# A change to a kernel

A Trainium2 kernel in Tile for eight cores. Each change is traced through the code before it is run; then its result is given, and at the end why.

## The inputs

From the reference program:

~~~python
D_MODEL = 1024
BATCH = 1
SEQ = 256
DEPTH = 1
MEM_LEN = 256
NSA_HEAD_DIM = 64
NSA_WIDTH = D_MODEL // 2
NSA_HEADS = NSA_WIDTH // NSA_HEAD_DIM
NSA_KV_GROUPS = 2
NSA_Q_PER_KV = NSA_HEADS // NSA_KV_GROUPS
CMP_BLOCK = 32
CMP_STRIDE = 16
CMP_HIDDEN = 2 * NSA_HEAD_DIM
SLC_BLOCK = 64
SLC_TOPN = 16
SLC_QBLOCK = 64
WIN = 512
WIN_QBLOCK = 128
FORCE_SCORE = 1e4
HG_DK = 128
HG_DV = HG_DK
HG_HEADS = (D_MODEL - NSA_WIDTH) // HG_DK
HG_CHUNK = 64
XA_HEADS = 4
XA_HEAD_DIM = D_MODEL // XA_HEADS
PEER_HEADS = 8
PEER_NKEYS = 128
PEER_N_EXPERTS = PEER_NKEYS * PEER_NKEYS
PEER_DKEY = 128
PEER_TOPK = 16
PEER_TOKEN_BLOCK = 128
IN_SPLITS = (NSA_WIDTH,) + (NSA_KV_GROUPS * NSA_HEAD_DIM,) * 6 + (NSA_HEADS * 3,) + (HG_HEADS * HG_DK, HG_HEADS * HG_DK, HG_HEADS * HG_DV, HG_HEADS * HG_DV)
IN_COLS = sum(IN_SPLITS)
LN_EPS = 1e-5
NEG_INF = -1e30
DEEPNORM_ALPHA = (2.0 * DEPTH) ** 0.25
DEEPNORM_BETA = (8.0 * DEPTH) ** -0.25
_drawn_inputs = setup_float32
def setup_float32(seed: int = 0) -> dict:
    key = jax.random.key(0)
    ks = jax.random.split(key, 18)
    def nrm(k, shape, scale):
        return jax.random.normal(k, shape, jnp.float32) * scale
    D = D_MODEL
    return {
        'x': nrm(ks[0], (BATCH, SEQ, D), 1.0),
        'mem': nrm(ks[1], (BATCH, MEM_LEN, D), 1.0),
        'w_in': nrm(ks[2], (DEPTH, D, IN_COLS), D ** -0.5),
        'cmp_pos': nrm(ks[3], (DEPTH, 2, CMP_BLOCK, NSA_HEAD_DIM), 0.1),
        'cmp_w1': nrm(ks[4], (DEPTH, 2, CMP_BLOCK * NSA_HEAD_DIM, CMP_HIDDEN), (CMP_BLOCK * NSA_HEAD_DIM) ** -0.5),
        'cmp_w2': nrm(ks[5], (DEPTH, 2, CMP_HIDDEN, NSA_HEAD_DIM), CMP_HIDDEN ** -0.5),
        'hgrn_lb_logits': nrm(ks[6], (DEPTH + 1, HG_HEADS, HG_DK), 0.5),
        'hgrn_norm_w': 1.0 + nrm(ks[7], (DEPTH, HG_HEADS, HG_DV), 0.02),
        'w_out': nrm(ks[8], (DEPTH, D, D), D ** -0.5 * DEEPNORM_BETA),
        'xa_wq': nrm(ks[9], (DEPTH, D, D), D ** -0.5),
        'xa_wkv': nrm(ks[10], (DEPTH, D, 2 * D), D ** -0.5),
        'xa_wo': nrm(ks[11], (DEPTH, D, D), D ** -0.5 * DEEPNORM_BETA),
        'peer_wq': nrm(ks[12], (DEPTH, D, PEER_HEADS * PEER_DKEY), D ** -0.5),
        'peer_subkeys': nrm(ks[13], (DEPTH, PEER_HEADS, 2, PEER_NKEYS, PEER_DKEY // 2), (PEER_DKEY // 2) ** -0.5),
        'peer_down': nrm(ks[14], (DEPTH, PEER_N_EXPERTS, D), D ** -0.5),
        'peer_up': nrm(ks[15], (DEPTH, PEER_N_EXPERTS, D), DEEPNORM_BETA),
        'ln_g': 1.0 + nrm(ks[16], (DEPTH, 3, D), 0.02),
        'ln_b': nrm(ks[17], (DEPTH, 3, D), 0.02),
    }
def setup_float32(seed=0):
    import zlib
    import numpy as np
    out = dict(_drawn_inputs(seed))
    spreads = {}
    factors = {'hgrn_norm_w': 3.239}
    for name, (base, spread) in spreads.items():
        noise = np.random.default_rng([zlib.crc32(name.encode()), seed]).standard_normal(out[name].shape)
        drawn = base * np.exp(spread * noise) if base else spread * noise
        out[name] = jnp.asarray(drawn.astype(out[name].dtype))
    for name, factor in factors.items():
        out[name] = (out[name] * factor).astype(out[name].dtype)
    return out
def setup_inputs():
    return {k: jnp.asarray(v).astype(jnp.bfloat16) for k, v in setup_float32(0).items()}
~~~

## The kernel

This version passes the check below. Parts that the changes do not touch are left out, as marked.

~~~python
import numpy as np
import concourse.bass as bass
import concourse.tile as tile
from concourse import mybir
from concourse.kernels.custom_comms.mesh import (
    tile_mesh_allgather_device,
    tile_mesh_alltoall_device,
)
AX = ("core_a", "core_b", "hbm")
F32 = mybir.dt.float32
BF = mybir.dt.bfloat16
U32 = mybir.dt.uint32
ACT = mybir.ActivationFunctionType
OP = mybir.AluOpType
XX = mybir.AxisListType.X
GROUPS = [list(range(8))]
ALPHA = 2.0 ** 0.25
EPS = 1e-5
NEG = -1e30
DBG = []
def input_shard_spec():
    return {
        "cmp_pos": (None, "core_b", None, None),
        "cmp_w1": (None, "core_b", None, "hbm"),
        "cmp_w2": (None, "core_b", "hbm", None),
        "peer_down": (None, AX, None),
        "peer_up": (None, AX, None),
    }
def _bf16(a):
    import ml_dtypes
    return np.ascontiguousarray(a).astype(ml_dtypes.bfloat16)
def _consts():
# ... lines 33 to 44 left out
    for L in range(1, 8):
        B = 1 << L
# ... lines 47 to 51 left out
    cf = np.zeros((8, 128, 24), np.float32)
# ... lines 53 to 65 left out
def kernel(tc, ins, outs):
    nc = tc.nc
    V, A, T, G = nc.vector, nc.scalar, nc.tensor, nc.gpsimd
    def dbg(name, ap, dt=None):
        if name in DBG:
            shp = list(ap.shape)
            d = nc.dram_tensor("dbg_" + name, shp, ap.dtype)
            nc.sync.dma_start(out=d[tuple(slice(None) for _ in shp)], in_=ap)
# ... lines 74 to 81 left out
    cst = es.enter_context(tc.tile_pool(name="cst", bufs=1))
    wl = es.enter_context(tc.tile_pool(name="wl", bufs=1))
    sm = es.enter_context(tc.tile_pool(name="sm", bufs=1))
    psA = es.enter_context(tc.tile_pool(name="psA", bufs=4, space=bass.MemoryType.PSUM))
    psB = es.enter_context(tc.tile_pool(name="psB", bufs=2, space=bass.MemoryType.PSUM))
    psC = es.enter_context(tc.tile_pool(name="psC", bufs=2, space=bass.MemoryType.PSUM))
    dep = lambda a, b: tc.add_manual_dep(
        a.ins, b.ins.name, mybir.DependencyInfo(mybir.DependencyClass.Sync, mybir.DependencyReason.DATA), reason="order"
    )
    def bank(name, shape, dt=F32):
        return psA.tile(shape, dt, name=name, tag="g")
    def bankB(name, shape, dt=F32):
        return psB.tile(shape, dt, name=name, tag="b")
    def bankC(name, shape, dt=F32):
        return psC.tile(shape, dt, name=name, tag="c")
    A.preload_act_table_set("natural_log_exp_and_others")
    cb = cst.tile([128, 286], BF, name="cb")
    cf = cst.tile([128, 24], F32, name="cf")
    ones = cst.tile([128, 128], BF, name="ones")
    iota_it = cst.tile([128, 128, 8], BF, name="iota_it")
    lt = cst.tile([128, 1536], BF, name="lt")
# ... lines 103 to 105 left out
    eps = cst.tile([128, 1], F32, name="eps")
# ... lines 107 to 109 left out
    big = es.enter_context(tc.tile_pool(name="big", bufs=1))
    stg = es.enter_context(tc.tile_pool(name="stg", bufs=7))
    NDOWN, E1_, E2_, E3_ = 6, 4, 10, 12
    dT = big.tile([128, 16, 8, 128], BF, name="dT", tag="dT")
    xs_pool = tc.tile_pool(name="early", bufs=1)
# ... lines 115 to 119 left out
    xs = ep.tile([128, 2, 1024], BF, name="xs", tag="xs")
    lbl = ep.tile([128, 2], BF, name="lbl")
# ... lines 122 to 125 left out
    g4 = pid // 4
    hh = pid // 2
    wA = ep.tile([128, 8, 128], BF, name="wA")
    wC2 = ep.tile([128, 8, 2, 64], BF, name="wC2")
    wq2 = ep.tile([128, 8, 2, 64], BF, name="wq2")
    wV = ep.tile([128, 8, 131], BF, name="wV")
    w1 = ep.tile([128, 16, 64], BF, name="w1")
    w2 = ep.tile([64, 64], BF, name="w2")
    pos = ep.tile([16, 128], BF, name="pos")
    wF = ep.tile([128, 8, 128], BF, name="wF")
    wIG = ep.tile([128, 8, 256], BF, name="wIG")
    wQ = ep.tile([128, 8, 128], BF, name="wQ")
    nrm = ep.tile([128, 128], BF, name="nrm")
    mem = ep.tile([128, 2, 1024], BF, name="mem", tag="xs")
    wkv = ep.tile([128, 8, 512], BF, name="wkv")
    lnr = cst.tile([48, 128], BF, name="lnr")
    sk = cst.tile([128, 16, 64], BF, name="sk")
    w_out = wl.tile([128, 8, 1024], BF, name="w_out", tag="w_out")
    wq = wl.tile([128, 8, 256], BF, name="wq")
    wo = wl.tile([128, 2, 1024], BF, name="wo")
    pwq = wl.tile([128, 8, 1024], BF, name="pwq", tag="pwq")
    def ld(dst, col, n, src=None, eng=None):
        return (eng or nc.sync).dma_start(out=dst, in_=(w_in if src is None else src)[:, :, bass.ds(col, n)])
    ld(wF[:], hh * 128 + 1816, 128)
    nc.sync.dma_start(
        out=lbl[:], in_=ins["hgrn_lb_logits"][:, bass.ds(hh, 1), :].rearrange("l h d -> d (l h)")
    )
    ppid = nc.gpsimd.partition_id()
# ... lines 154 to 157 left out
    tt4 = tpid // 4
    ld(wC2[:, :, 0, :], (hh - g4 * 2) * 128 + g4 * 64 + 512, 64)
    nc.sync.dma_start(out=pos[:], in_=ins["cmp_pos"][0, 0].rearrange("(i two) d -> i (two d)", two=2))
    nc.sync.dma_start(out=cf[:], in_=cf_d[bass.ds(pid, 1), :, :].rearrange("o p f -> (o p) f"))
    nc.sync.dma_start(out=w1[:], in_=ins["cmp_w1"][0, 0].rearrange("(r p) c -> p r c", p=128))
    ld(wQ[:], hh * 128 + 1304, 128)
    nc.sync.dma_start(out=w2[:], in_=ins["cmp_w2"][0, 0])
    ld(wq2[:, :, 0, :], pid * 64, 64)
    ld(wA[:, :, 0:64], g4 * 64 + 768, 64)
    ld(wA[:, :, 64:128], g4 * 64 + 1024, 64)
    ld(wV[:, :, 128:131], pid * 3 + 1280, 3)
    nc.sync.dma_start(out=lt[:, 0:1024], in_=lt_d[:, 0:1024])
    ld(wIG[:, :, 0:128], hh * 128 + 2328, 128)
    nc.sync.dma_start(
        out=nrm[:], in_=ins["hgrn_norm_w"][0, bass.ds(hh, 1), :].to_broadcast([128, 128])
    )
    nc.sync.dma_start(out=lnr[0:24, :], in_=ins["ln_g"][0].rearrange("l (k p) -> (l k) p", p=128))
    nc.sync.dma_start(out=lnr[24:48, :], in_=ins["ln_b"][0].rearrange("l (k p) -> (l k) p", p=128))
    gates = {}
    gates["cs"] = ld(wIG[:, :, 128:256], hh * 128 + 2840, 128)
    ld(wV[:, :, 0:64], g4 * 64 + 896, 64)
    ld(wV[:, :, 64:128], g4 * 64 + 1152, 64)
    wosrc = ins["w_out"][0].rearrange("(k p) c -> p k c", p=128)
    for i in (2, 3, 0, 1):
        nc.sync.dma_start(out=w_out[:, 2 * i : 2 * i + 2, :], in_=wosrc[:, 2 * i : 2 * i + 2, :])
    wkvs = ins["xa_wkv"][0].rearrange("(k p) c -> p k c", p=128)
    nc.sync.dma_start(out=mem[:], in_=ins["mem"][0].rearrange("(k p) d -> p k d", p=128))
    ld(wkv[:, :, 0:256], hh * 256, 256, wkvs)
    gates["e1"] = ld(wkv[:, :, 256:512], hh * 256 + 1024, 256, wkvs)
    ld(wq[:], hh * 256, 256, ins["xa_wq"][0].rearrange("(k p) c -> p k c", p=128))
    nc.sync.dma_start(
        out=wo[:], in_=ins["xa_wo"][0].rearrange("(k p) c -> p k c", p=128)[:, bass.ds(hh * 2, 2), :]
    )
    nc.sync.dma_start(out=sk[:], in_=ins["peer_subkeys"][0].rearrange("h c n d -> n (h c) d"))
    nc.sync.dma_start(out=lt[:, 1024:1536], in_=lt_d[:, 1024:1536])
    pws = ins["peer_wq"][0].rearrange("(k p) c -> p k c", p=128)
    for i in range(4):
        l = nc.sync.dma_start(out=pwq[:, 2 * i : 2 * i + 2, :], in_=pws[:, 2 * i : 2 * i + 2, :])
        gates.setdefault("x1", l)
    dsrc = ins["peer_down"][0].rearrange("(e p) d -> p e d", p=128)
    usrc = ins["peer_up"][0].rearrange("(e p) d -> p e d", p=128)
    wz = cst.tile([128, 512], BF, name="wz")
    V.memset(wz[:], 0.0)
    V.memset(ones[:], 1.0)
    V.memset(eps[:], EPS)
    zero = ep.tile([128, 128], F32, name="zero")
    cs = ep.tile([64, 8, 32], F32, name="cs")
    cr = ep.tile([64, 8, 32], F32, name="cr")
    sndH = ep.tile([128, 8, 32], BF, name="sndH")
    sndN = ep.tile([128, 8, 32], BF, name="sndN")
    rcvH = cst.tile([128, 8, 32], BF, name="rcvH")
    rcvN = cst.tile([128, 8, 32], BF, name="rcvN")
    snd2 = ep.tile([128, 8, 8, 32], BF, name="snd2")
    rcv2 = ep.tile([128, 8, 8, 32], BF, name="rcv2")
    G.memset(cs[:], 0.0)
    G.memset(sndH[:], 0.0)
    def warm(n, cols=512):
        for _ in range(n):
            pw = bankC("warm", [128, 512])
            T.matmul(pw[:, 0:cols], lhsT=wz[:, 0:128], rhs=wz[:, 0:cols], start=True, stop=True)
    warm(4)
    xT = ep.tile([128, 8, 256], BF, name="xT", tag="xT")
    for tt in range(2):
        for kh in range(2):
            pt = bank("pt_x", [128, 4, 128], BF)
            for k in range(4):
                k_ = kh * 4 + k
                T.transpose(pt[:, k, :], xs[:, tt, k_ * 128 : (k_ + 1) * 128], ident)
            (A.copy if kh == 0 else V.tensor_copy)(xT[:, kh * 4 : kh * 4 + 4, tt * 128 : (tt + 1) * 128], pt[:])
    own = bass.ds(tth * 128, 128)
    G.tensor_copy(wC2[:, :, 1, :], wC2[:, :, 0, :])
    lb = ep.tile([128, 6], F32, name="lb")
# ... lines 230 to 232 left out
    V.reciprocal(lb[:, 1:2], lb[:, 0:1])
    V.tensor_scalar(lb[:, 2:3], lb[:, 1:2], -1.0, 1.0, OP.mult, OP.add)
    fe = ep.tile([128, 2, 128], F32, name="fe")
    l1 = ep.tile([128, 2, 128], F32, name="l1")
    l2 = ep.tile([128, 2, 128], F32, name="l2")
    lk = ep.tile([128, 2, 128], F32, name="lk")
    kk = ep.tile([128, 128], F32, name="kk")
    bb = ep.tile([128, 2, 128], F32, name="bb")
    one1 = ep.tile([128, 1], F32, name="one1")
    V.memset(one1[:], 1.0)
    def decay(u):
        A.activation(l1[:, u], fe[:, u], ACT.Ln, scale=lb[:, 1:2], bias=one1[:])
        A.activation(l2[:, u], fe[:, u], ACT.Ln, bias=one1[:])
    def mm8(out, lhsT, rhs):
        for k in range(8):
            T.matmul(out, lhsT=lhsT(k), rhs=rhs(k), start=k == 0, stop=k == 7)
    pso1 = bank("ps_f1", [128, 128])
    mm8(pso1[:], lambda k: wF[:, k, :], lambda k: xT[:, k, own])
    A.activation(fe[:, 1], pso1[:], ACT.Exp, scale=-1.0)
    V.tensor_scalar_min(fe[:, 1], fe[:, 1], 1.0e30)
# ... lines 253 to 255 left out
    pt = bank("pt_pos", [128, 16], BF)
    T.transpose(pt[:], pos[:], ident[0:16, 0:16])
    posT = ep.tile([128, 2, 8], BF, name="posT")
# ... lines 259 to 266 left out
    cbuf = ep.tile([128, 2, 16, 8], BF, name="cbuf")
# ... lines 268 to 275 left out
    qh = ep.tile([128, 128], F32, name="qh")
    A.copy(qh[:], psq[:])
    bo = bb[:, 1]
    D = ep.tile([128, 4, 128], F32, name="D")
    D2 = ep.tile([128, 3, 128], F32, name="D2")
    Ee = ep.tile([128, 7, 128], F32, name="Ee")
    sel = ep.tile([128, 7, 128], F32, name="sel")
    qk = ep.tile([128, 7, 128], BF, name="qk")
    qk0 = ep.tile([128, 3, 128], BF, name="qk0")
    eb = ep.tile([128, 128], F32, name="eb")
    def sel_part(levels, which):
        for L in levels:
            B = 1 << L
            sv = sel[:, L - 1, :].rearrange("p (n b) -> p n b", b=B)
            src = (qh if which else kk)[:].rearrange("p (n b) -> p n b", b=B)
            hf = slice(B // 2, B) if which else slice(0, B // 2)
            G.tensor_copy(sv[:, :, hf], src[:, :, hf])
    def levels_D(E, dst, lo, hi):
        for L in range(lo, hi):
            B = 1 << L
            nb = 128 // B
            bv = bo.rearrange("p (n b) -> p n b", b=B)
            Dv = dst[:, L - lo, :].rearrange("p (n b) -> p n b", b=B)
            mid = bv[:, :, B // 2 - 1 : B // 2].to_broadcast([128, nb, B // 2])
            E.tensor_tensor(Dv[:, :, 0 : B // 2], mid, bv[:, :, 0 : B // 2], OP.subtract)
            E.tensor_tensor(Dv[:, :, B // 2 : B], bv[:, :, B // 2 : B], mid, OP.subtract)
# ... lines 302 to 312 left out
    hsq = ep.tile([64, 15], F32, name="hsq")
    hx = ep.tile([64, 15], F32, name="hx")
    hg = ep.tile([64, 15], BF, name="hg")
# ... lines 316 to 326 left out
    qT = ep.tile([128, 256], BF, name="qT")
    kT = ep.tile([128, 256], BF, name="kT")
# ... lines 329 to 347 left out
    def pat_mm(levels):
        pat = bankC("pat", [128, 4, 128])
        for j, L in enumerate(levels):
            if L:
                T.matmul(pat[:, j, :], lhsT=qk[:, L - 1, :], rhs=qk[:, L - 1, :], start=True, stop=True)
            else:
                T.matmul(pat[:, j, :], lhsT=qk0[:, 1, :], rhs=qk0[:, 0, :], start=True, stop=True)
        return pat
    atT = ep.tile([128, 8, 128], BF, name="atT")
    atT2 = ep.tile([128, 4, 128], BF, name="atT2")
# ... lines 358 to 360 left out
    nm = ep.tile([128, 2, 3], F32, name="nm")
    ssum = ep.tile([128, 2, 2], F32, name="ssum")
    coef = ep.tile([128, 2, 2], F32, name="coef")
    ssc = ep.tile([128, 2], F32, name="ssc")
    coc = ep.tile([128, 2], F32, name="coc")
    pN = {
        (qt, ty): ep.tile([128, 128 * (qt + 1)], BF, name=f"pN{qt}{ty}") for qt in range(2) for ty in range(2)
    }
    pC = ep.tile([128, 2, 15], BF, name="pC")
    sps = {}
    def scores(qt, ty):
        nk = 128 * (qt + 1)
        pr = slice(64 * ty, 64 * ty + 64)
        s = sps[qt, ty] = bank("ps_s", [128, 256])
        T.matmul(s[:, 0:nk], lhsT=qT[pr, qt * 128 : (qt + 1) * 128], rhs=kT[pr, 0:nk], start=True, stop=False)
        T.matmul(s[:, nk - 128 : nk], lhsT=ident, rhs=causal, start=False, stop=True)
    def smax(qt, ty):
        nk = 128 * (qt + 1)
        s = sps[qt, ty]
        V.tensor_reduce(nm[:, qt, 1 + ty : 2 + ty], s[:, 0:nk], axis=XX, op=OP.max, negate=True)
        A.activation(
            pN[qt, ty][:], s[:, 0:nk], ACT.Exp, bias=nm[:, qt, 1 + ty : 2 + ty], accum_out=ssum[:, qt, ty : ty + 1],
        )
# ... lines 384 to 388 left out
    gex = ep.tile([128, 2, 3], F32, name="gex")
# ... lines 390 to 402 left out
    kpb = ep.tile([128, 128], BF, name="kpb")
    A.activation(kpb[:], lk[:, 0], ACT.Exp, bias=lb[:, 4:5])
    A.activation(eb[:], bo, ACT.Exp)
    iN = ep.tile([128, 2, 128], BF, name="iN")
# ... lines 407 to 412 left out
    sg = ep.tile([128, 128], F32, name="sg")
    sgg = ep.tile([128, 128], F32, name="sgg")
    A.activation(sg[:], psg[:], ACT.Exp, scale=-1.0)
    pt = bankB("pt_kp", [128, 128], BF)
    T.transpose(pt[:], kpb[:], ident)
    kpT = ep.tile([128, 128], BF, name="kpT")
# ... lines 419 to 423 left out
    ck = ep.tile([64, 32], F32, name="ck")
    V.tensor_reduce(ck[:], cr[:].rearrange("p r f -> p f r"), axis=XX, op=OP.add)
    ckb = ep.tile([64, 32], BF, name="ckb")
# ... lines 427 to 443 left out
    for qt in range(2):
        A.activation(pC[:, qt, :], sc[:, qt, :], ACT.Exp, bias=nm[:, qt, 0:1], accum_out=ssc[:, qt : qt + 1])
    pss = bankB("ps_st", [128, 128])
    T.matmul(pss[:], lhsT=kpT[:], rhs=iN[:, 0, :], start=True, stop=True)
    V.tensor_tensor(atT2[:], pat2[:], lv[:, 0:4, :], OP.mult)
    S0 = ep.tile([128, 128], BF, name="S0")
    V.tensor_scalar_mul(S0[:], pss[:], cf[:, 0:1])
    vc = ep.tile([15, 2, 64], BF, name="vc")
    V.tensor_tensor(ssc[:], ssc[:], gex[:, :, 0], OP.mult)
    V.reciprocal(coc[:], ssc[:])
    V.tensor_tensor(coc[:], coc[:], cf[:, 4:6], OP.mult)
    pso_ = bankB("ps_ho", [128, 128])
    for j, L in enumerate((4, 5, 6, 7)):
        T.matmul(pso_[:], lhsT=atT[:, L, :], rhs=iN[:, 1, :], start=j == 0, stop=False)
    for L in range(4):
        T.matmul(pso_[:], lhsT=atT2[:, L, :], rhs=iN[:, 1, :], start=False, stop=False)
    vN = ep.tile([128, 2, 2, 2, 64], BF, name="vN")
    psv = bank("ps_v", [128, 2, 128])
    for tt in range(2):
        mm8(psv[:, tt], lambda k: xT[:, k, tt * 128 : (tt + 1) * 128], lambda k: wV[:, k, 0:128])
    T.matmul(pso_[:], lhsT=qk0[:, 2, :], rhs=S0[:], start=False, stop=True)
    pTs = ep.tile([128, 6, 128], BF, name="pTs")
    A.copy(pTs[:], pTp[:])
    hs_ = ep.tile([128, 2], F32, name="hs_")
    hjunk = ep.tile([128, 128], F32, name="hjunk")
    V.tensor_scalar(sg[:], sg[:], 1.0e30, 1.0, OP.min, OP.add)
    V.tensor_tensor(sgg[:], psg[:], nrm[:], OP.mult)
    pTc = bankC("pt_c", [15, 2, 128], BF)
    for qt in range(2):
        V.tensor_scalar_mul(pC[:, qt, :], pC[:, qt, :], coc[:, qt : qt + 1])
# ... lines 474 to 480 left out
    pCs = ep.tile([15, 2, 128], BF, name="pCs")
    V.tensor_copy(pCs[:], pTc[:])
    for tt in range(2):
        (V.tensor_copy if tt else A.copy)(
            vN[:, tt], psv[:, tt].rearrange("p (y d) -> p y d", y=2).unsqueeze(2).to_broadcast([128, 2, 2, 64])
        )
    oh = ep.tile([128, 128], BF, name="oh")
    V.tensor_tensor(sgg[:], sgg[:], sg[:], OP.mult)
    V.scalar_tensor_tensor(oh[:], pso_[:], hs_[:, 1:2], sgg[:], OP.mult, OP.mult)
    pt = bank("pt_oh", [128, 128], BF)
    T.transpose(pt[:], oh[:], ident)
    A.copy(sndH[:, bass.ds(ath * 4, 4), :], pt[:].rearrange("p (s t) -> p s t", s=4))
    tile_mesh_alltoall_device(tc, rcvH[:], sndH[:], replica_groups=GROUPS, stream="hg")
    pt = bankB("pt_ln", [128, 48], BF)
    T.transpose(pt[:], lnr[:], ident[0:48, 0:48])
    lng = cst.tile([128, 6, 8, 32], F32, name="lng")
    lngs = cst.tile([128, 48], F32, name="lngs")
    V.tensor_copy(lngs[:], pt[:])
    oN = bank("ps_oN", [128, 256])
    for qt in range(2):
        q = slice(qt * 128, qt * 128 + 128)
        first = True
        for (qq, ty, kt, b) in order:
            if qq != qt:
                continue
            T.matmul(oN[:, q], lhsT=vN[:, kt, ty].rearrange("p a d -> p (a d)"), rhs=pTs[:, b, :], start=first, stop=False)
            first = False
        T.matmul(oN[:, q], lhsT=vc[:].rearrange("p a d -> p (a d)"), rhs=pCs[:, qt, :], start=False, stop=True)
    dep(
        gates["e1"],
        V.tensor_scalar_mul(sndN[:], oN[:].rearrange("p (s t) -> p s t", s=8), cf[:, 6:7]),
    )
    tile_mesh_alltoall_device(tc, rcvN[:], sndN[:], replica_groups=GROUPS, stream="nsa")
    G.tensor_copy(lng[:].rearrange("p l k t -> p (l k) t"), lngs[:].unsqueeze(2).to_broadcast([128, 48, 32]))
    xres = cst.tile([128, 8, 32], BF, name="xres")
    G.tensor_copy(xres[:], xT[:, :, bass.ds(ppid * 32, 32)])
    G.iota(iota_it[:], [[1, 128], [0, 8]], base=0, channel_multiplier=0, allow_small_or_imprecise_dtypes=True)
    G.memset(snd2[:], 0.0)
    memT = ep.tile([128, 8, 256], BF, name="memT", tag="xT")
    def mem_T(tt):
        pt = bankB("pt_m", [128, 8, 128], BF)
        for k in range(8):
            T.transpose(pt[:, k, :], mem[:, tt, k * 128 : (k + 1) * 128], ident)
        A.copy(memT[:, :, tt * 128 : (tt + 1) * 128], pt[:])
    kvk = cst.tile([128, 2, 256], BF, name="kvk")
    kvv = cst.tile([128, 2, 256], BF, name="kvv")
    def mem_k(d2):
        ps = bankC("ps_mk", [128, 256])
        for k in range(8):
            T.matmul(ps[:], lhsT=wkv[:, k, d2 * 128 : (d2 + 1) * 128], rhs=memT[:, k, :], start=k == 0, stop=k == 7)
        A.mul(kvk[:, d2, :], ps[:], 1.0 / 16)
    def mem_v(mt):
        ps = bankC("ps_mv", [128, 256])
        for k in range(8):
            T.matmul(ps[:], lhsT=memT[:, k, mt * 128 : (mt + 1) * 128], rhs=wkv[:, k, 256:512], start=k == 0, stop=k == 7)
        V.tensor_copy(kvv[:, mt, :], ps[:])
    hN = cst.tile([128, 4, 32], BF, name="hN")
    pwo = bank("ps_wo", [128, 8, 32])
    T.matmul(pwo[:].rearrange("p k t -> p (k t)"), lhsT=wz[:, 0:128], rhs=wz[:, 0:256], start=True, stop=False)
    for k in range(4):
        for ct in range(8):
            T.matmul(
                pwo[:, ct, :], lhsT=w_out[:, 4 + k, ct * 128 : ct * 128 + 128],
                rhs=rcvH[:, bass.ds(tt4 + 2 * k, 1), :].rearrange("p o t -> p (o t)"), start=False, stop=False,
            )
    mem_T(0)
    mem_T(1)
    V.tensor_tensor(hN[:], rcvN[:, 0::2], rcvN[:, 1::2], OP.add)
    for k in range(4):
        for ct in range(8):
            T.matmul(
                pwo[:, ct, :], lhsT=w_out[:, k, ct * 128 : ct * 128 + 128], rhs=hN[:, k, :], start=False, stop=k == 3 and ct == 7
            )
    skT = cst.tile([128, 8, 128], BF, name="skT")
    def sk_T():
        pt = bankB("pt_sk", [128, 8, 128], BF)
        for h in range(8):
            T.transpose(pt[:, h, :], sk[:, 2 * h : 2 * h + 2, :].rearrange("p a d -> p (a d)"), ident)
        A.copy(skT[:], pt[:])
    dl = []
    dw = []
    def down_ld(e):
        if e < 8:
            if not dw:
                dw.append(wl.tile([128, 8, 1024], BF, name="dw", tag="w_out"))
            dst = dw[0][:, e, :]
        else:
            dst = stg.tile([128, 1024], BF, name="dst", tag="dst")[:]
        dl.append((nc.sync.dma_start(out=dst, in_=dsrc[:, e, :]), dst))
    dps = {}
    def down_T(e):
        pt = dps[e] = (bankC if e % 2 else bankB)("pt_d", [128, 8, 128], BF)
        for k in range(8):
            T.transpose(pt[:, k, :], dl[e][1][:, k * 128 : (k + 1) * 128], ident)
    def down_E(e, eng=None):
        (eng or A.copy)(dT[:, e], dps.pop(e)[:])
    def layer_norm(acc, res, li, outs_, n=32, steps=False, bg=lambda: None):
        sh = [128, 8, n]
        nm_ = "_%d" % n
        y = sm.tile(sh, F32, name="ln_y", tag="ln_y" + nm_)
        yb = sm.tile([128, 8, 2, n], BF, name="ln_yb", tag="ln_yb" + nm_)
        gm = sm.tile(sh, F32, name="ln_gm", tag="ln_gm" + nm_)
        m2 = sm.tile([128, n], F32, name="ln_m2", tag="ln_m2" + nm_)
        var = sm.tile([128, n], F32, name="ln_v", tag="ln_v" + nm_)
        gw, bw = lng[:, li, :, 0:n], lng[:, 3 + li, :, 0:n]
        V.scalar_tensor_tensor(y[:], res, ALPHA, acc, OP.mult, OP.add)
        A.activation(yb[:, :, 1, :], y[:], ACT.Square)
        V.tensor_copy(yb[:, :, 0, :], y[:])
        V.tensor_tensor(y[:], y[:], gw, OP.mult)
        yield
        st = bank("ps_ln", [128, 2, n])
        for k in range(8):
            T.matmul(
                st[:].rearrange("p a t -> p (a t)"), lhsT=ones[:], rhs=yb[:, k].rearrange("p a t -> p (a t)"),
                start=k == 0, stop=k == 7,
            )
        bg()
        A.activation(m2[:], st[:, 0], ACT.Square, scale=1.0 / 1024)
        V.scalar_tensor_tensor(var[:], st[:, 1], 1.0 / 1024, m2[:], OP.mult, OP.subtract)
        V.tensor_scalar_max(var[:], var[:], 0.0)
        A.activation(var[:], var[:], ACT.Ln, bias=eps[:])
        V.scalar_tensor_tensor(
            gm[:], st[:, 0].unsqueeze(1).to_broadcast(sh), -1.0 / 1024, gw, OP.mult, OP.mult
        )
        V.tensor_tensor(y[:], y[:], gm[:], OP.add)
        A.activation(var[:], var[:], ACT.Exp, scale=-0.5)
        V.tensor_tensor(y[:], y[:], var[:].unsqueeze(1).to_broadcast(sh), OP.mult)
        yield [eng.tensor_tensor(o, y[:], bw, OP.add) for eng, o in outs_]
    def ln_now(*a, **k):
        return list(layer_norm(*a, **k))[-1]
    mem_k(0)
    x1f = cst.tile([128, 8, 32], F32, name="x1f")
    x1 = cst.tile([128, 8, 32], BF, name="x1")
    x1a = ep.tile([128, 8, 8, 32], BF, name="x1a")
    dep(gates["x1"], ln_now(pwo[:], xres[:], 0, ((V, x1[:]), (G, x1f[:])))[0])
    dbg("x1", x1[:])
    tile_mesh_allgather_device(
        tc, x1a[:].rearrange("p r k t -> p r (k t)"), x1[:].rearrange("p k t -> p (k t)"), "R p f -> S p R f",
        replica_groups=GROUPS,
    )
    mem_k(1)
    mem_v(0)
    mem_v(1)
    warm(1)
    for e in range(4):
        down_ld(e)
    qx = cst.tile([128, 2, 128], BF, name="qx")
    psx = bank("ps_xq", [128, 2, 128])
    for d2 in range(2):
        for k in range(8):
            T.matmul(
                psx[:, d2].rearrange("p (r t) -> p r t", r=4), lhsT=wq[:, k, d2 * 128 : (d2 + 1) * 128],
                rhs=x1a[:, bass.ds(tth * 4, 4), k, :], start=k == 0, stop=k == 7,
            )
    V.tensor_copy(qx[:], psx[:])
    s_ = bank("ps_xs", [128, 256])
    for d2 in range(2):
        T.matmul(s_[:], lhsT=qx[:, d2, :], rhs=kvk[:, d2, :], start=d2 == 0, stop=d2 == 1)
    xst = cst.tile([128, 4], F32, name="xst")
    V.tensor_reduce(xst[:, 0:1], s_[:], axis=XX, op=OP.max, negate=True)
    px = cst.tile([128, 256], BF, name="px")
    A.activation(px[:], s_[:], ACT.Exp, bias=xst[:, 0:1], accum_out=xst[:, 1:2])
    V.reciprocal(xst[:, 2:3], xst[:, 1:2])
    V.tensor_scalar_mul(px[:], px[:], xst[:, 2:3])
    sk_T()
    warm(3)
    pt = bank("pt_px", [128, 2, 128], BF)
    for mt in range(2):
        T.transpose(pt[:, mt, :], px[:, mt * 128 : (mt + 1) * 128], ident)
    pxT = cst.tile([128, 2, 128], BF, name="pxT")
    V.tensor_copy(pxT[:], pt[:])
    pxo = bank("ps_xo", [128, 2, 128])
    for d2 in range(2):
        for mt in range(2):
            T.matmul(
                pxo[:, d2, :], lhsT=kvv[:, mt, d2 * 128 : (d2 + 1) * 128], rhs=pxT[:, mt, :],
                start=mt == 0, stop=mt == 1,
            )
    ox = cst.tile([128, 2, 128], BF, name="ox")
    V.tensor_copy(ox[:], pxo[:])
    for half in range(2):
        ps = bankC("ps_xwo", [128, 4, 128])
        for c4 in range(4):
            ct = half * 4 + c4
            for d2 in range(2):
                T.matmul(
                    ps[:, c4, :], lhsT=wo[:, d2, ct * 128 : (ct + 1) * 128], rhs=ox[:, d2, :],
                    start=d2 == 0, stop=d2 == 1,
                )
        if half == 0:
            V.tensor_copy(snd2[:, bass.ds(vth * 4, 4), 0:4, :], ps[:].rearrange("p c (j t) -> p j c t", j=4))
        else:
            s2 = A.copy(snd2[:, bass.ds(ath * 4, 4), 4:8, :], ps[:].rearrange("p c (j t) -> p j c t", j=4))
    tile_mesh_alltoall_device(
        tc, rcv2[:].rearrange("p r c t -> p r (c t)"), snd2[:].rearrange("p r c t -> p r (c t)"), replica_groups=GROUPS
    )
    for e in range(4, 12):
        down_ld(e)
    dep(dl[4][0], s2)
    for e in range(2):
        down_T(e)
    down_E(0)
    down_E(1, V.tensor_copy)
    warm(3)
    ps = bank("ps_xa", [128, 8, 32])
    for r in range(8):
        T.matmul(
            ps[:].rearrange("p k t -> p (k t)"), lhsT=ident, rhs=rcv2[:, r].rearrange("p k t -> p (k t)"),
            start=r == 0, stop=r == 7,
        )
    x2f = cst.tile([128, 8, 32], F32, name="x2f")
    x2h = cst.tile([128, 2, 8, 32], BF, name="x2h")
    x2w = ln_now(ps[:], x1f[:], 1, ((V, x2h[:, 0]), (V, x2f[:])), bg=lambda: [down_T(e) for e in range(2, 6)])[0]
    for e in range(12, 16):
        down_ld(e)
    dep(dl[12][0], x2w)
    V.tensor_tensor(x2h[:, 1], x2f[:], x2h[:, 0], OP.subtract)
    A.preload_act_table_set("gelu_and_others")
    down_E(2)
# ... lines 700 to 702 left out
    x2a = cst.tile([128, 8, 256], BF, name="x2a")
    tile_mesh_allgather_device(
        tc, x2a[:], x2h[:, 0].rearrange("p k t -> p (k t)"), "R p f -> S p R f", replica_groups=GROUPS
    )
    ps = bank("ps_pq", [128, 8, 2, 32])
    for ct in range(8):
        for k in range(8):
            T.matmul(
                ps[:, ct], lhsT=pwq[:, k, ct * 128 : (ct + 1) * 128], rhs=x2h[:, :, k, :], start=k == 0, stop=k == 7,
            )
    down_T(6)
    down_E(6)
    down_T(7)
    down_E(7)
    qpf = cst.tile([128, 8, 32], F32, name="qpf")
    qp = cst.tile([128, 2, 8, 32], BF, name="qp")
    V.tensor_copy(qpf[:], ps[:, :, 1, :])
    V.tensor_tensor(qpf[:], qpf[:], ps[:, :, 0, :], OP.add)
    V.tensor_copy(qp[:, 0], qpf[:])
    V.tensor_tensor(qp[:, 1], qpf[:], qp[:, 0], OP.subtract)
    ga = wl.tile([128, 32, 256], BF, name="ga", tag="w_out")[:, 0:16, :]
    x2r = x2a[:].rearrange("p r (k t) -> p r k t", k=8)
    def expert_a(e):
        ps = bank("ps_a", [128, 8, 32])
        for k in range(8):
            T.matmul(ps[:], lhsT=dT[:, e, k, :], rhs=x2r[:, :, k, :], start=k == 0, stop=k == 7)
        A.activation(ga[:, e, :], ps[:].rearrange("p r t -> p (r t)"), ACT.Gelu)
    expert_a(0)
    psc = [bankC("psc", [128, 256]) for _ in range(2)]
    for h in range(8):
        u, h4 = h // 4, h % 4
        for c in range(2):
            pr = slice(64 * c, 64 * c + 64)
# ... lines 736 to 741 left out
    lp = es.enter_context(tc.tile_pool(name="late", bufs=1))
    up = lp.tile([128, 16, 1024], BF, name="up")
    ul = []
    for i in range(8):
        q, hf = slice(256 * (i // 2), 256 * (i // 2) + 256), slice(8 * (i % 2), 8 * (i % 2) + 8)
        ul.append(nc.sync.dma_start(out=up[:, hf, q], in_=usrc[:, hf, q]))
        dep(ul[i], ul[i - 2] if i >= 2 else dl[14 + i][0])
    def steps(lo, hi):
        for e in range(lo, hi):
            if e + 7 < 16:
                down_T(e + 7)
                down_E(e + 7)
            expert_a(e)
    steps(1, E1_)
    vals = lp.tile([128, 2, 2, 16], F32, name="vals")
    idx = lp.tile([128, 2, 2, 16], U32, name="idx")
    idf = lp.tile([128, 2, 2, 16], F32, name="idf")
    dif = lp.tile([128, 2, 16], F32, name="dif")
    idx2 = lp.tile([128, 2, 2, 16, 16], BF, name="idx2")
    uc = [(u, c) for u in range(2) for c in range(2)]
    srep = {k: lp.tile([128, 128], F32, name="srep%d%d" % k) for k in uc}
# ... lines 763 to 777 left out
    NC = 88
    cand = lp.tile([128, 2, NC], F32, name="cand")
    crep = lp.tile([128, 2, NC], F32, name="crep")
    top = lp.tile([128, 2, 16], F32, name="top")
    pos2 = lp.tile([128, 2, 16], U32, name="pos2")
    posf = lp.tile([128, 2, 16], BF, name="posf")
    bpos = lp.tile([128, 2, 16], U32, name="bpos")
    bf_ = lp.tile([128, 2, 16], BF, name="bf_")
    mk = lp.tile([128, 2, 2, 16], F32, name="mk")
    mku = lp.tile([128, 2, 16], U32, name="mku")
    wg = lp.tile([128, 2, 16], F32, name="wg")
    wd = lp.tile([128, 2, 16], F32, name="wd")
    wst = lp.tile([128, 2, 4], F32, name="wst")
    rt = lp.tile([128, 3, 2, 16], BF, name="rt")
    rtT = lp.tile([128, 3, 32], BF, name="rtT")
# ... lines 793 to 814 left out
    eq = lp.tile([128, 2, 2, 16, 16], BF, name="eq")
# ... lines 816 to 818 left out
    )
    V.scalar_tensor_tensor(mku[:], mk[:, 0], 3.0, mk[:, 1], OP.add, OP.add)
    V.tensor_tensor(eq[:, 0], eq[:, 0], idx2[:, 0], OP.mult)
    V.tensor_tensor(bpos[:], pos2[:], mku[:], OP.bitwise_and)
    V.tensor_copy(bf_[:], bpos[:])
    V.tensor_scalar(wd[:], wg[:], -1.0, 1.0, OP.mult, OP.add)
    V.tensor_tensor(
        eq[:, 1], iota_ak.unsqueeze(1).to_broadcast([128, 2, 16, 16]),
# ... lines 827 to 829 left out
    V.tensor_tensor(eq[:, 1], eq[:, 1], idx2[:, 1], OP.mult)
    V.scalar_tensor_tensor(wg[:], wg[:], 1.0, wd[:], OP.add, OP.mult)
    with nc.allow_low_precision(reason="sums of integers below 128"):
        V.tensor_reduce(
            rt[:, 0:2].rearrange("p c u k -> p (c u) k"),
            eq[:].rearrange("p c u a k -> p (c u) k a"), axis=XX, op=OP.add,
        )
    V.tensor_reduce(wst[:, :, 1], wg[:], axis=XX, op=OP.add)
    V.reciprocal(wst[:, :, 2:3], wst[:, :, 1:2])
    V.tensor_tensor(rt[:, 2], wg[:], wst[:, :, 2:3].to_broadcast([128, 2, 16]), OP.mult)
# ... lines 840 to 842 left out
    NG = 4
    gr = [lp.tile([128, 8, 16, 8], BF, name=f"gr{j}") for j in range(NG)]
    ohs = {}
    def onehots(j):
        ts = slice(j * 8, j * 8 + 8)
        oh1 = lp.tile([128, 128, 8], BF, name="oh1", tag="oh1", bufs=2)
        oh2 = lp.tile([128, 128, 8], BF, name="oh2", tag="oh2", bufs=2)
        def bc(i):
            return rtT[:, i, ts].unsqueeze(1).to_broadcast([128, 128, 8])
        V.tensor_tensor(oh1[:], iota_it[:], bc(0), OP.is_equal)
        V.tensor_tensor(oh2[:], iota_it[:], bc(1), OP.is_equal)
        V.tensor_tensor(oh1[:], oh1[:], bc(2), OP.mult)
        ohs[j] = (oh1, oh2)
    def gate_out(j):
        oh1, oh2 = ohs[j]
        gs = lp.tile([128, 128, 8], BF, name="gs", tag="gs", bufs=2)
        for q4 in range(2):
            pg = bankC("pg", [128, 4, 128])
            for i in range(4):
                T.matmul(pg[:, i, :], lhsT=oh2[:, :, q4 * 4 + i], rhs=oh1[:, :, q4 * 4 + i], start=True, stop=True)
            A.copy(gs[:, :, q4 * 4 : q4 * 4 + 4], pg[:].rearrange("p j i -> p i j"))
        tile_mesh_alltoall_device(
            tc, gr[j][:].rearrange("p r e t -> p r (e t)"), gs[:].rearrange("p (c e) t -> p c (e t)", c=8),
            replica_groups=GROUPS, stream="gates",
        )
    Hs = {}
    def make_H(j):
        H = lp.tile([128, 16, 8, 8], BF, name="H", tag="H", bufs=2)
        gv = ga.rearrange("p e (r t) -> p e r t", r=8)[:, :, :, j * 8 : j * 8 + 8]
        V.tensor_tensor(H[:], gv, gr[j][:].rearrange("p r e t -> p e r t"), OP.mult)
        Hs[j] = H
    rcv4 = [lp.tile([128, 8, 8, 8], BF, name=f"rcv4{j}") for j in range(NG)]
    x3 = cst.tile([128, NG, 8, 8], BF, name="x3")
    def finish(j):
        pf = bank("ps_fs", [128, 8, 8])
        for r in range(8):
            T.matmul(
                pf[:].rearrange("p k t -> p (k t)"), lhsT=ident, rhs=rcv4[j][:, r].rearrange("p k t -> p (k t)"),
                start=r == 0, stop=r == 7,
            )
        ts = slice(j * 8, j * 8 + 8)
        ln = layer_norm(pf[:], x2f[:, :, ts], 2, ((V, x3[:, j]),), n=8)
        next(ln)
        yield
        next(ln)
        yield
        if j == 0:
            fr = wl.tile([8, 8, 1024], BF, name="fr0", tag="pwq")[:]
        elif j == 3:
            fr = wl.tile([8, 8, 1024], BF, name="fr3", tag="w_out")[:]
        else:
            if not frd:
                frd.append(big.tile([8, 2, 8, 1024], BF, name="frd", tag="dT"))
            fr = frd[0][:, j - 1]
        fo = lp.tile([8, 1024], BF, name=f"fo{j}", tag="fo", bufs=2)
        for h in range(2):
            pt = bank("pt_f", [8, 4, 128], BF)
            for k in range(4):
                T.transpose(pt[:, k, :], x3[:, j, h * 4 + k, :], ident)
            (V.tensor_copy if h == 0 else A.copy)(
                fo[:, h * 512 : h * 512 + 512], pt[:].rearrange("p k d -> p (k d)")
            )
        tile_mesh_allgather_device(
            tc, fr, fo[:], "R p f -> S p R f", replica_groups=GROUPS, stream="final"
        )
        nc.sync.dma_start(
            out=outs[0][0].rearrange("(r g t) d -> g t r d", r=8, g=NG)[j], in_=fr
        )
        yield
    pend = []
    frd = []
    def hook():
        if pend:
            try:
                next(pend[0])
            except StopIteration:
                pend.pop(0)
    def expert_u(j, hooks):
        H = Hs[j]
        ps = bankB("ps_u", [128, 8, 8, 8])
        for dt_ in range(8):
            for e in range(16):
                T.matmul(
                    ps[:, dt_].rearrange("p s t -> p (s t)"), lhsT=up[:, e, dt_ * 128 : (dt_ + 1) * 128],
                    rhs=H[:, e].rearrange("p r t -> p (r t)"), start=e == 0, stop=e == 15,
                )
            if dt_ in hooks:
                hooks[dt_]()
        snd4 = lp.tile([128, 8, 8, 8], BF, name="snd4", tag="snd4", bufs=2)
        V.tensor_copy(snd4[:, :, 0:4, :], ps[:, 0:4].rearrange("p d s t -> p s d t"))
        A.copy(snd4[:, :, 4:8, :], ps[:, 4:8].rearrange("p d s t -> p s d t"))
        tile_mesh_alltoall_device(
            tc, rcv4[j][:].rearrange("p r k t -> p r (k t)"), snd4[:].rearrange("p r k t -> p r (k t)"),
            replica_groups=GROUPS, stream="parts",
        )
        pend.append(finish(j))
    onehots(0)
    steps(E1_, E2_)
    gate_out(0)
    onehots(1)
    steps(E2_, E3_)
    gate_out(1)
    onehots(2)
    steps(E3_, 16)
    A.preload_act_table_set("natural_log_exp_and_others")
    make_H(0)
    def h2():
        gate_out(2)
        make_H(1)
        onehots(3)
    expert_u(0, {1: h2, 5: lambda: gate_out(3)})
    std = {3: hook, 5: hook, 0: hook}
    expert_u(1, {0: lambda: make_H(2), 4: hook, 6: hook})
    expert_u(2, {0: lambda: make_H(3), 2: hook, 4: hook, 6: hook})
    expert_u(3, {2: hook, 4: hook, 6: hook})
    while pend:
        hook()
    ms.__exit__(None, None, None)
    es.close()
~~~

## The check

Each version is built for the chip and then run in the instruction-level simulator with its race detector on. The run must end, and the outputs must be finite and agree with the reference within bounds. A version can fail by a data race, a semaphore race, a deadlock, NaN or inf, wrong values, a read of memory that it has not written, or a refusal by the build. The simulator fills memory that was never written with NaN and refuses most reads of bytes that still belong to an earlier tile. Tile gives a tile its slot at its first write; tiles of one tag take their slots in the order in which the code first writes them, while other ready work may be reordered; a deadlock over slots is found when the kernel is built. The race detector takes semaphore waits and drains, with what follows from them, as order. Queue order serves between TensorE's matmuls and transposes, except in the row-tile case below; on another engine it does not order a compute instruction's write after an earlier compute instruction's read, whatever the distance. It also counts as data races, when nothing orders them, two engines on one PSUM bank and 32-partition quadrant, reads included; two matmuls from different row tiles of one tiling mode into one bank and quadrant; and two Pool instructions in which different Q7 cores both read or both write the same 16 partitions, the cores being counted from each operand's start partition. A wait on an engine's compute instruction covers its earlier compute instructions. Most reads of SBUF or PSUM bytes last written under another tensor's name are refused, padding included.

## Change 1, to the kernel above

~~~diff
--- before.py
+++ after.py
@@ -183,8 +183,8 @@
     wkvs = ins["xa_wkv"][0].rearrange("(k p) c -> p k c", p=128)
     nc.sync.dma_start(out=mem[:], in_=ins["mem"][0].rearrange("(k p) d -> p k d", p=128))
     ld(wkv[:, :, 0:256], hh * 256, 256, wkvs)
-    gates["e1"] = ld(wkv[:, :, 256:512], hh * 256 + 1024, 256, wkvs)
-    ld(wq[:], hh * 256, 256, ins["xa_wq"][0].rearrange("(k p) c -> p k c", p=128))
+    ld(wkv[:, :, 256:512], hh * 256 + 1024, 256, wkvs)
+    gates["e1"] = ld(wq[:], hh * 256, 256, ins["xa_wq"][0].rearrange("(k p) c -> p k c", p=128))
     nc.sync.dma_start(
         out=wo[:], in_=ins["xa_wo"][0].rearrange("(k p) c -> p k c", p=128)[:, bass.ds(hh * 2, 2), :]
     )
@@ -506,10 +506,7 @@
             T.matmul(oN[:, q], lhsT=vN[:, kt, ty].rearrange("p a d -> p (a d)"), rhs=pTs[:, b, :], start=first, stop=False)
             first = False
         T.matmul(oN[:, q], lhsT=vc[:].rearrange("p a d -> p (a d)"), rhs=pCs[:, qt, :], start=False, stop=True)
-    dep(
-        gates["e1"],
-        V.tensor_scalar_mul(sndN[:], oN[:].rearrange("p (s t) -> p s t", s=8), cf[:, 6:7]),
-    )
+    V.tensor_scalar_mul(sndN[:], oN[:].rearrange("p (s t) -> p s t", s=8), cf[:, 6:7])
     tile_mesh_alltoall_device(tc, rcvN[:], sndN[:], replica_groups=GROUPS, stream="nsa")
     G.tensor_copy(lng[:].rearrange("p l k t -> p (l k) t"), lngs[:].unsqueeze(2).to_broadcast([128, 48, 32]))
     xres = cst.tile([128, 8, 32], BF, name="xres")
@@ -528,7 +525,7 @@
         ps = bankC("ps_mk", [128, 256])
         for k in range(8):
             T.matmul(ps[:], lhsT=wkv[:, k, d2 * 128 : (d2 + 1) * 128], rhs=memT[:, k, :], start=k == 0, stop=k == 7)
-        A.mul(kvk[:, d2, :], ps[:], 1.0 / 16)
+        return lambda: A.mul(kvk[:, d2, :], ps[:], 1.0 / 16)
     def mem_v(mt):
         ps = bankC("ps_mv", [128, 256])
         for k in range(8):
@@ -545,7 +542,7 @@
             )
     mem_T(0)
     mem_T(1)
-    V.tensor_tensor(hN[:], rcvN[:, 0::2], rcvN[:, 1::2], OP.add)
+    dep(gates["e1"], V.tensor_tensor(hN[:], rcvN[:, 0::2], rcvN[:, 1::2], OP.add))
     for k in range(4):
         for ct in range(8):
             T.matmul(
@@ -569,7 +566,7 @@
         dl.append((nc.sync.dma_start(out=dst, in_=dsrc[:, e, :]), dst))
     dps = {}
     def down_T(e):
-        pt = dps[e] = (bankC if e % 2 else bankB)("pt_d", [128, 8, 128], BF)
+        pt = dps[e] = (bank if e in (6, 7) else bankC if e % 2 and e < 8 else bankB)("pt_d", [128, 8, 128], BF)
         for k in range(8):
             T.transpose(pt[:, k, :], dl[e][1][:, k * 128 : (k + 1) * 128], ident)
     def down_E(e, eng=None):
@@ -608,7 +605,7 @@
         yield [eng.tensor_tensor(o, y[:], bw, OP.add) for eng, o in outs_]
     def ln_now(*a, **k):
         return list(layer_norm(*a, **k))[-1]
-    mem_k(0)
+    kev = mem_k(0)
     x1f = cst.tile([128, 8, 32], F32, name="x1f")
     x1 = cst.tile([128, 8, 32], BF, name="x1")
     x1a = ep.tile([128, 8, 8, 32], BF, name="x1a")
@@ -618,7 +615,8 @@
         tc, x1a[:].rearrange("p r k t -> p r (k t)"), x1[:].rearrange("p k t -> p (k t)"), "R p f -> S p R f",
         replica_groups=GROUPS,
     )
-    mem_k(1)
+    kev()
+    mem_k(1)()
     mem_v(0)
     mem_v(1)
     warm(1)
@@ -643,7 +641,7 @@
     V.reciprocal(xst[:, 2:3], xst[:, 1:2])
     V.tensor_scalar_mul(px[:], px[:], xst[:, 2:3])
     sk_T()
-    warm(3)
+    warm(2)
     pt = bank("pt_px", [128, 2, 128], BF)
     for mt in range(2):
         T.transpose(pt[:, mt, :], px[:, mt * 128 : (mt + 1) * 128], ident)
@@ -690,7 +688,7 @@
         )
     x2f = cst.tile([128, 8, 32], F32, name="x2f")
     x2h = cst.tile([128, 2, 8, 32], BF, name="x2h")
-    x2w = ln_now(ps[:], x1f[:], 1, ((V, x2h[:, 0]), (V, x2f[:])), bg=lambda: [down_T(e) for e in range(2, 6)])[0]
+    x2w = ln_now(ps[:], x1f[:], 1, ((V, x2h[:, 0]), (V, x2f[:])), bg=lambda: [down_T(e) for e in range(2, 8)])[0]
     for e in range(12, 16):
         down_ld(e)
     dep(dl[12][0], x2w)
@@ -710,9 +708,7 @@
             T.matmul(
                 ps[:, ct], lhsT=pwq[:, k, ct * 128 : (ct + 1) * 128], rhs=x2h[:, :, k, :], start=k == 0, stop=k == 7,
             )
-    down_T(6)
     down_E(6)
-    down_T(7)
     down_E(7)
     qpf = cst.tile([128, 8, 32], F32, name="qpf")
     qp = cst.tile([128, 2, 8, 32], BF, name="qp")
@@ -720,13 +716,14 @@
     V.tensor_tensor(qpf[:], qpf[:], ps[:, :, 0, :], OP.add)
     V.tensor_copy(qp[:, 0], qpf[:])
     V.tensor_tensor(qp[:, 1], qpf[:], qp[:, 0], OP.subtract)
-    ga = wl.tile([128, 32, 256], BF, name="ga", tag="w_out")[:, 0:16, :]
+    gat = wl.tile([128, 16, 512], BF, name="ga", tag="w_out")[:].rearrange("p a (b c) -> p (a b) c", b=2)
+    ga = {0: gat[:, 0:12, :], 12: gat[:, 12:16, :]}
     x2r = x2a[:].rearrange("p r (k t) -> p r k t", k=8)
     def expert_a(e):
         ps = bank("ps_a", [128, 8, 32])
         for k in range(8):
             T.matmul(ps[:], lhsT=dT[:, e, k, :], rhs=x2r[:, :, k, :], start=k == 0, stop=k == 7)
-        A.activation(ga[:, e, :], ps[:].rearrange("p r t -> p (r t)"), ACT.Gelu)
+        A.activation(ga[e // 12 * 12][:, e % 12, :], ps[:].rearrange("p r t -> p (r t)"), ACT.Gelu)
     expert_a(0)
     psc = [bankC("psc", [128, 256]) for _ in range(2)]
     for h in range(8):
@@ -867,10 +864,12 @@
         )
     Hs = {}
     def make_H(j):
-        H = lp.tile([128, 16, 8, 8], BF, name="H", tag="H", bufs=2)
-        gv = ga.rearrange("p e (r t) -> p e r t", r=8)[:, :, :, j * 8 : j * 8 + 8]
-        V.tensor_tensor(H[:], gv, gr[j][:].rearrange("p r e t -> p e r t"), OP.mult)
-        Hs[j] = H
+        Hs[j] = []
+        for lo, hi in ((0, 12), (12, 16)):
+            H = lp.tile([128, hi - lo, 8, 8], BF, name="H", tag="H%d" % lo, bufs=2)
+            gv = ga[lo].rearrange("p e (r t) -> p e r t", r=8)[:, :, :, j * 8 : j * 8 + 8]
+            V.tensor_tensor(H[:], gv, gr[j][:].rearrange("p r e t -> p e r t")[:, lo:hi], OP.mult)
+            Hs[j].append(H)
     rcv4 = [lp.tile([128, 8, 8, 8], BF, name=f"rcv4{j}") for j in range(NG)]
     x3 = cst.tile([128, NG, 8, 8], BF, name="x3")
     def finish(j):
@@ -885,6 +884,8 @@
         next(ln)
         yield
         next(ln)
+        if j == NG - 1:
+            warm(6)
         yield
         if j == 0:
             fr = wl.tile([8, 8, 1024], BF, name="fr0", tag="pwq")[:]
@@ -913,9 +914,9 @@
     frd = []
     def hook():
         if pend:
-            try:
-                next(pend[0])
-            except StopIteration:
+            pend[0][1] += 1
+            next(pend[0][0])
+            if pend[0][1] == 3:
                 pend.pop(0)
     def expert_u(j, hooks):
         H = Hs[j]
@@ -924,7 +925,7 @@
             for e in range(16):
                 T.matmul(
                     ps[:, dt_].rearrange("p s t -> p (s t)"), lhsT=up[:, e, dt_ * 128 : (dt_ + 1) * 128],
-                    rhs=H[:, e].rearrange("p r t -> p (r t)"), start=e == 0, stop=e == 15,
+                    rhs=H[e // 12][:, e % 12].rearrange("p r t -> p (r t)"), start=e == 0, stop=e == 15,
                 )
             if dt_ in hooks:
                 hooks[dt_]()
@@ -935,26 +936,24 @@
             tc, rcv4[j][:].rearrange("p r k t -> p r (k t)"), snd4[:].rearrange("p r k t -> p r (k t)"),
             replica_groups=GROUPS, stream="parts",
         )
-        pend.append(finish(j))
+        pend.append([finish(j), 0])
     onehots(0)
-    steps(E1_, E2_)
+    steps(E1_, 9)
     gate_out(0)
     onehots(1)
-    steps(E2_, E3_)
+    steps(9, 11)
     gate_out(1)
     onehots(2)
-    steps(E3_, 16)
+    steps(11, 14)
+    gate_out(2)
+    onehots(3)
+    make_H(0)
+    steps(14, 16)
     A.preload_act_table_set("natural_log_exp_and_others")
-    make_H(0)
-    def h2():
-        gate_out(2)
-        make_H(1)
-        onehots(3)
-    expert_u(0, {1: h2, 5: lambda: gate_out(3)})
-    std = {3: hook, 5: hook, 0: hook}
-    expert_u(1, {0: lambda: make_H(2), 4: hook, 6: hook})
-    expert_u(2, {0: lambda: make_H(3), 2: hook, 4: hook, 6: hook})
-    expert_u(3, {2: hook, 4: hook, 6: hook})
+    expert_u(0, {1: lambda: gate_out(3), 4: lambda: make_H(1)})
+    expert_u(1, {2: lambda: make_H(2), 4: hook, 6: hook})
+    expert_u(2, {0: hook, 1: lambda: make_H(3), 4: hook, 6: hook})
+    expert_u(3, {0: hook, 3: hook, 6: hook})
     while pend:
         hook()
     ms.__exit__(None, None, None)
~~~

### Trace

1. Hunks in order.
 - (a) `gates["e1"]` moves from the second `wkv` load to the `wq` load.
 - (b) The `dep` around the `sndN` multiply goes.
 - (c) `mem_k` returns its `kvk` evacuation as a lambda.
 - (d) `dep(gates["e1"], ...)` now names the `hN` add.
 - (e) `down_T` picks psA for e 6 and 7, psC for odd e below 8, psB otherwise.
 - (f) `kev` runs after the x1 allgather.
 - (g) One `warm` fewer.
 - (h) `bg` transposes e 2..7, and the later `down_T(6)`, `down_T(7)` go.
 - (i) `ga` becomes a dict of two views of one `w_out`-tag tile.
 - (j) `make_H` writes two tiles, tags `H0` and `H12`.
 - (k) `finish(3)` gains `warm(6)`; `hook` counts to 3.
 - (l) The final schedule of `steps`, `gate_out`, `onehots` and `make_H` is rearranged.

2. Hunks a, b, d. The `wq` load on the sync queue now waits for the `hN` add, which reads `rcvN` and so needs every core's send. Could that send, or anything `hN` needs, sit behind the held load? In the version before, the first `pwq` load already waits for x1 through `gates["x1"]`, and x1 is computed from `rcvN` through `hN`. The `nsa` exchange is coded after those loads and still completed with sync held, so its sends are not behind them. The loads now behind `wq` (`wo`, `sk`, `lt[:, 1024:1536]`, `pwq`) stood behind the old e1 gate as well, and no printed line between `sndN` and `hN` reads them. The second half of `wkv` is only released earlier. No cycle follows.

3. Hunks c, f. Is `ps_mk` lost or overwritten before `kev()`? Its psC slot stays live until that read. `ln_now` takes only a `bank` tile, with an empty default `bg`, so psC is untouched meanwhile. `kev()` then reads slot one while `mem_k(1)` takes the other of two. The lambda closes over its own call's `ps`, so `kvk[:, 0]` and `kvk[:, 1]` are both written before the `s_` matmuls.

4. Hunks e, h. Inside the x2 layer norm psA holds `ps_xa`, `ps_ln`, `pt_d` 6 and `pt_d` 7, which is four of four. Earlier psA tiles have their readers already coded. Next comes `ps_pq`, taking the slot of `ps_xa`, freed by the `scalar_tensor_tensor` that reads `acc` before the transposes. The next, `ps_a`, takes the slot of `ps_ln`, whose readers are the layer norm's own instructions. In psB, e 2 and 4 fill two slots; in psC, e 3 and 5 fill two. `down_E(2)` is printed; the lines that evacuate 3 to 5 are left out, but the hunk leaves them alone. `dl[6]` and `dl[7]` exist, since `down_ld(4..11)` ran before. A transposed bank of [8,128] bf16 is 2048 bytes, one bank.
 From `steps` on, e 8..15 use psB, each with `down_E` straight after `down_T`, so psC is left to `psc` and `pg`. No slot cycle appears.

5. Hunk i. `gat` is 16 × 512 × 2 = 16384 bytes, as before and as `dw`. Row e of the flattened view starts at byte 512e: `ga[0]` covers bytes 0..6143 and `ga[12]` covers 6144..8191. `expert_a(0)` writes `ga[0][:, 0]`, `expert_a(11)` writes `ga[0][:, 11]`, `expert_a(12)` writes `ga[12][:, 0]`, `expert_a(15)` writes `ga[12][:, 3]`. The indices are right. The slot passes from `dw` at `expert_a(0)`, after the transposes of e 0..7 that read it. `dw` covered the same 16384 bytes.

6. Hunk j. Per j, H0 is 12 × 64 × 2 = 1536 bytes and H12 is 512 bytes, together the old 2048. Shapes agree: `gr` rearranged is [128,16,8,8] and is sliced 0:12 and 12:16. In `expert_u`, e = 11 reads `H[0][:, 11]` and e = 12 reads `H[1][:, 0]`. `make_H(2)` reuses the slots of j = 0 after `expert_u(0)` has been coded, so that reuse is sound.

7. Hunk k. `finish` has three yields, so three `next` calls reach the output DMA and the entry is popped without a fourth.
 - `expert_u(1)` hooks run finish(0) parts 1 and 2.
 - `expert_u(2)` runs finish(0) part 3, then finish(1) parts 1 and 2.
 - `expert_u(3)` runs finish(1) part 3, then finish(2) parts 1 and 2.
 - The `while` runs finish(2) part 3 and finish(3) parts 1 to 3.
 All four outputs are stored. `warm` writes psC only.

8. Hunk l, order of `expert_a`.
 - `expert_a(0)` stands alone, and `steps(1, E1_)` gives 1..3.
 - `steps(E1_, 9)` gives 4..8, then `gate_out(0)`.
 - `steps(9, 11)` gives 9 and 10; `steps(11, 14)` gives 11, 12 and 13.
 - Then come `gate_out(2)`, `onehots(3)`, `make_H(0)`.
 - Only then does `steps(14, 16)` give 14 and 15.
 Does `make_H(0)` need 14 and 15? It loops over `((0, 12), (12, 16))`. The first pass reads `ga[0]` rows 0..11, all written. The second reads `ga[12]` rows 0..3, which are experts 12, 13, 14 and 15, for columns t 0..7 of each r. Rows 2 and 3 (bytes 7168..8191) have no writer under the name `ga` yet: their only writes are the two later `A.activation(ga[e // 12 * 12][:, e % 12, :], ...)`.

9. Could Tile put the multiply after those writes? It reads in the code before they are written, so the recorded dependence is write after read: the Gelu of experts 14 and 15 waits for the multiply. Splitting the tile protects only H0; H12 spans all four rows. Bytes 7168..8191 were last written under `dw` (its row 3 holds bytes 6144..8191), loaded by `down_ld(3)`. The read therefore meets another tensor's bytes, which the check refuses, on every core and every schedule.

10. Remaining order. `onehots(3)` reuses the buffers of j = 1 after `gate_out(1)`. `gate_out(3)` is coded in `expert_u(0)` before `make_H(3)`. `make_H(1)` stands before `expert_u(1)`, by which time all 16 experts are written.

11. The gate and bank changes close. One fault stands: `make_H(0)` reads experts 14 and 15 before their Gelu writes. It does not depend on timing and comes before any output could be compared. The forecast is a refused read of bytes still belonging to the earlier `w_out`-tag tile, with wrong values as what would follow if the read were let through.

Verdict before the run: it reads memory that it has not written, or goes out of bounds (chance of passing: 3 in 100).

### Result

The version read memory that it had not written, or went out of bounds.

~~~text
concourse.bass_interp.WorkerFailure: Worker process crashed during simulation: 1 (exit code 1), 2 (exit code 1), 3 (exit code 1), 4 (exit code 1), 5 (exit code 1), 6 (exit code 1), 7 (exit code 1), 8 (exit code 1)
Worker 1 raised RuntimeError: Attempt to read data for sbuf tensor ga_1134 (id: 135) accessed memory that's potentially conflicting with
- dw_824 (line 562, id: 111)
(The other workers' errors are in this exception's `raised`, and on stderr.)
~~~

## Trying a fix

Steps 8 and 9 found this fault. The tensor `ga_1134` is the `w_out`-tag tile that the H12 pass of `make_H(0)` reads, and `dw_824`, made at line 562, is the earlier tile whose bytes still stand in the rows of experts 14 and 15.

~~~diff
--- before.py
+++ after.py
@@ -864,7 +864,7 @@
         )
     Hs = {}
-    def make_H(j):
-        Hs[j] = []
-        for lo, hi in ((0, 12), (12, 16)):
+    def make_H(j, parts=((0, 12), (12, 16))):
+        Hs.setdefault(j, [])
+        for lo, hi in parts:
             H = lp.tile([128, hi - lo, 8, 8], BF, name="H", tag="H%d" % lo, bufs=2)
             gv = ga[lo].rearrange("p e (r t) -> p e r t", r=8)[:, :, :, j * 8 : j * 8 + 8]
@@ -948,6 +948,7 @@
     gate_out(2)
     onehots(3)
-    make_H(0)
+    make_H(0, ((0, 12),))
     steps(14, 16)
+    make_H(0, ((12, 16),))
     A.preload_act_table_set("natural_log_exp_and_others")
     expert_u(0, {1: lambda: gate_out(3), 4: lambda: make_H(1)})
~~~

The early multiply now reads only rows 0 to 11, and the H12 multiply follows the Gelu writes of experts 14 and 15. `Hs[0]` still holds H0, then H12, before `expert_u(0)`. Tiles, tags and the 2048 bytes per j are unchanged, and each H tag keeps its order. The remaining risk is a race in the new tail that the refused read hid; the traced orders show none, so it weighs little. Chance of passing: 88 in 100.

The patched version passed the check.

The run confirms that the patched version passes as a whole; it was not run on a chip, and no run tested a single hunk alone. The patch cures the fault. The early H0 multiply stays; given up is only the early place of the H12 multiply, rows of experts 12 and 13 included. `make_H(1)` to `make_H(3)` already stand after `steps(14, 16)`, so no other place needs mending.

## Why change 1 failed

The deciding rule is the check as stated: it refuses most reads of bytes last written under another tensor's name. A read coded before its writer is not held for that write: between the two, Tile records only that the write waits for the read. Before the change, `make_H(0)` stood after `steps(E3_, 16)`, so all 16 experts were written first.

A chip would give wrong values (not run): the code's order makes it multiply gates by old `peer_down` weights, loaded by `down_ld(3)`, in place of the Gelu outputs of experts 14 and 15 in the first token group.

The trace in hindsight. Steps 8 and 9 decided it, and they hold: the message names the two tensors that they arrive at, and the byte ranges recount correctly. Step 4 has one false phrase: "psC is left to `psc` and `pg`"; `warm(6)` in `finish` also takes psC slots, as step 7 itself notes. Step 4 also rested on left-out lines for the evacuation of e 3 to 5. The patched version keeps the changes weighed in steps 2 to 7 and passed with them together.

To carry over. When a consumer is moved earlier among the steps that produce its input, list every index range it reads and find the producing write above it in the code; splitting the consumer helps only for the parts whose writers already stand above.
